# A change to a kernel

A Trainium2 kernel in Tile. Each change is traced through the code before it is run; then its result is given, and at the end why.

## The inputs

From the reference program:

~~~python
D_MODEL = 1024
BATCH = 1
SEQ = 512
DEPTH = 2
HEAD_DIM = 64
GRID_W = 64
BLOCK = 128
NA_HEADS = 8
NA_ROW_K = 8
NA_COL_K = 16
SW_Q_HEADS = 8
SW_KV_HEADS = 2
SW_WINDOW = 128
DIFF_HEADS = 4
N_BRANCH = 3
BRANCH_W = 512
D_FF = 2816
ROPE_THETA = 10000.0
EPS = 1e-6
NEG = -1e30
A_W = NA_HEADS * HEAD_DIM
B_QW = SW_Q_HEADS * HEAD_DIM
B_KVW = SW_KV_HEADS * HEAD_DIM
C_QKW = 2 * DIFF_HEADS * HEAD_DIM
C_VW = DIFF_HEADS * 2 * HEAD_DIM
SPLIT_SIZES = (A_W, A_W, A_W, B_QW, B_KVW, B_KVW, C_QKW, C_QKW, C_VW, N_BRANCH * D_MODEL)
IN_COLS = sum(SPLIT_SIZES)
kernel_name = "hybrid_natten_swa_diffattn_macaron_encoder"
_drawn_inputs = setup_inputs
def setup_inputs(seed: int = 0) -> dict:
    key = jax.random.key(seed)
    ks = jax.random.split(key, 24)
    L, D, F = DEPTH, D_MODEL, D_FF
    def nrm(k, shape, scale):
        return jax.random.normal(k, shape, jnp.float32) * scale
    def gain(k, n):
        return 1.0 + nrm(k, (L, n), 0.05)
    return {
        "x": nrm(ks[0], (BATCH, SEQ, D), 1.0),
        "ffn1_pre_g": gain(ks[1], D),
        "ffn1_w_gu": nrm(ks[2], (L, D, 2 * F), D ** -0.5),
        "ffn1_w_down": nrm(ks[3], (L, F, D), F ** -0.5),
        "ffn1_post_g": gain(ks[4], D),
        "mix_pre_g": gain(ks[5], D),
        "w_in": nrm(ks[6], (L, D, IN_COLS), D ** -0.5),
        "na_rpb": nrm(ks[7], (L, NA_HEADS, 2 * NA_ROW_K - 1, 2 * NA_COL_K - 1), 0.5),
        "sw_sink": nrm(ks[8], (L, SW_Q_HEADS), 1.0),
        "diff_lambda_q1": nrm(ks[9], (L, HEAD_DIM), 0.1),
        "diff_lambda_k1": nrm(ks[10], (L, HEAD_DIM), 0.1),
        "diff_lambda_q2": nrm(ks[11], (L, HEAD_DIM), 0.1),
        "diff_lambda_k2": nrm(ks[12], (L, HEAD_DIM), 0.1),
        "diff_subln_g": gain(ks[13], 2 * HEAD_DIM),
        "w_branch": nrm(ks[14], (L, N_BRANCH, BRANCH_W, D), BRANCH_W ** -0.5),
        "b_gate": nrm(ks[15], (L, N_BRANCH, D), 0.1),
        "w_out": nrm(ks[16], (L, D, D), D ** -0.5),
        "mix_post_g": gain(ks[17], D),
        "ffn2_pre_g": gain(ks[18], D),
        "ffn2_w_gu": nrm(ks[19], (L, D, 2 * F), D ** -0.5),
        "ffn2_w_down": nrm(ks[20], (L, F, D), F ** -0.5),
        "ffn2_post_g": gain(ks[21], D),
    }
def setup_inputs(seed=0):
    import zlib
    import numpy as np
    out = dict(_drawn_inputs(seed))
    spreads = {}
    factors = {'sw_sink': 8.0, 'diff_lambda_q1': 2.938, 'ffn2_post_g': 2.669}
    for name, (base, spread) in spreads.items():
        noise = np.random.default_rng([zlib.crc32(name.encode()), seed]).standard_normal(out[name].shape)
        drawn = base * np.exp(spread * noise) if base else spread * noise
        out[name] = __import__('jax').numpy.asarray(drawn.astype(out[name].dtype))
    for name, factor in factors.items():
        out[name] = (out[name] * factor).astype(out[name].dtype)
    return out
~~~

## The kernel

This version passes the check below.

~~~python
import math
from contextlib import ExitStack
import numpy as np
import concourse.bass as bass
import concourse.tile as tile
from concourse import mybir
from concourse._compat import with_exitstack
F32 = mybir.dt.float32
F32R = mybir.dt.float32r
AF = mybir.ActivationFunctionType
ALU = mybir.AluOpType
AX = mybir.AxisListType
P = 128
L = 2
D = 1024
KD = D // P
T = 512
NT = T // P
FF = 2816
KF = FF // P
HALVES = (slice(0, T // 2), slice(T // 2, T))
WHOLE = slice(0, T)
EPS = 1e-6
NEG = -1e30
WB = 8
FIRST = 4
TAIL_FF, TAIL_MIX = 1, 2
NBLOCKS = L * (
    2 * (2 * KF * KD + KF * KD + FIRST * KD + TAIL_FF * KF) + (54 + FIRST) * KD + 3 * 4 * KD + KD * KD + TAIL_MIX * KD
)
NTILES = NBLOCKS // WB
QA, KA, VA, QB, KB, VB, QC, KC, VC, GL = 0, 4, 8, 12, 16, 17, 18, 22, 26, 30
COLS = {}
NCOLS = 0
for _l in range(L):
    for _n, _w in (
        ("ffn1_pre_g", 8),
        ("ffn1_post_g", 8),
        ("mix_pre_g", 8),
        ("mix_post_g", 8),
        ("ffn2_pre_g", 8),
        ("ffn2_post_g", 8),
        ("b_gate", 24),
        ("diff_subln_g", 1),
    ):
        COLS[_n, _l] = NCOLS
        NCOLS += _w
ROWN = ("diff_lambda_q1", "diff_lambda_k1", "diff_lambda_q2", "diff_lambda_k2", "sw_sink")
ROWW = 4 * 64 + 8
RPBW = 80
CONSTW = 384 + 128
TABLEW = 512 + 512 + 512 + 384
def window(i):
    return max(0, i - 1), min(NT, i + 2)
def shape_constants():
    t = np.zeros((P, TABLEW), np.float32)
    d = np.arange(P) % 64
    inv = np.float32(10000.0) ** (-np.arange(0, 64, 2, dtype=np.float32) / np.float32(64))
    ang = np.arange(T, dtype=np.float32)[None, :] * inv[d % 32][:, None]
    t[:, 0:512] = np.cos(ang)
    t[:, 512:1024] = np.sin(ang) * np.where(d < 32, -1.0, 1.0)[:, None]
    at = 1024
    ci = np.arange(P) % 16
    for i, deltas in ((0, (0, 1)), (3, (-1, 0)), (1, (-1, 0, 1))):
        q = 16 * i + ci
        start = np.clip(q - 8, 0, 48)
        for dl in deltas:
            k = 16 * (i + dl) + ci
            ok = (k[None, :] >= start[:, None]) & (k[None, :] < start[:, None] + 16)
            t[:, at : at + P] = np.where(ok, 0.0, NEG)
            at += P
    c = np.zeros((P, CONSTW), np.float32)
    at = 0
    q = np.arange(P)[:, None]
    for dl in (-1, 0, 1):
        k = P * dl + np.arange(P)[None, :]
        c[:, at : at + P] = np.where(np.abs(q - k) <= 128, 0.0, NEG)
        at += P
    c[:, at : at + P] = np.eye(P)
    return t, c
@with_exitstack
def encoder_kernel(ctx: ExitStack, tc: tile.TileContext, order, xT, wts, cols, rows, rpb, consts, tables, out):
    nc = tc.nc
    PSUM = bass.MemoryType.PSUM
    cp = ctx.enter_context(tc.tile_pool(name="cp", bufs=1))
    sb = ctx.enter_context(tc.tile_pool(name="sb", bufs=1))
    ps = ctx.enter_context(tc.tile_pool(name="ps", bufs=1, space=PSUM))
    dr = ctx.enter_context(tc.tile_pool(name="dr", bufs=1, space=bass.MemoryType.DRAM))
    phase = [None]
    BUFS = {"h": 8, "x": 24, "t": 6, "r": 2, "wr": 3, "wh": 3, "wl": 3}
    ABUFS = {"f": {"a": 2 * KF}, "m": {"rr": 3, "tx": 6, "st": 16, "g": 10, "s": 8, "pt": 4}}
    PBUFS = {"mm": 3, "at": 4, "o": 1}
    def open_phase(kind):
        pool = ExitStack()
        phase[0] = (kind, pool.enter_context(tc.tile_pool(name=nm("ph"), bufs=1, reuse_waits="tile")))
        return pool
    serial = [0]
    def nm(s):
        serial[0] += 1
        return f"{s}{serial[0]}"
    def big(tag, dt=F32, shape=(P, T), name="v"):
        if tag in BUFS:
            return sb.tile(list(shape), dt, tag=tag, name=nm(name), bufs=BUFS[tag])
        kind, pool = phase[0]
        return pool.tile(list(shape), dt, tag=tag, name=nm(name), bufs=ABUFS[kind][tag])
    def small(tag, w=4, bufs=4):
        return sb.tile([P, w], F32, tag=tag, name=nm(tag), bufs=bufs)
    def bank(tag):
        return ps.tile([P, T], F32, tag=tag, name=nm(tag), bufs=PBUFS[tag])
    V, A, G, PE = nc.vector, nc.scalar, nc.gpsimd, nc.tensor
    def f(t):
        return t.bitcast(F32)
    cons = cp.tile([P, CONSTW], F32, tag="cons", name="cons")
    colt = cp.tile([P, NCOLS], F32, tag="colt", name="colt")
    rowt = cp.tile([P, L, ROWW], F32, tag="rowt", name="rowt")
    ones = cp.tile([P, P], F32, tag="ones", name="ones")
    half = cp.tile([P, NCOLS], F32, tag="half", name="half")
    nlam = cp.tile([P, L], F32, tag="nlam", name="nlam")
    nsink = cp.tile([P, L, 8], F32, tag="nsink", name="nsink")
    gsub = cp.tile([P, L], F32, tag="gsub", name="gsub")
    eps_t = cp.tile([P, 1], F32, tag="eps", name="eps_t")
    maskB = cons[:, 0:384]
    ident = cons[:, 384:512]
    h = [big("h", name="h") for _ in range(KD)]
    nc.scalar.dma_start(colt, cols)
    nc.scalar.dma_start(cons, consts)
    for hs in HALVES:
        for b in range(KD):
            nc.sync.dma_start(h[b][:, hs], xT[b * P : (b + 1) * P, hs])
    G.memset(ones, 1.0)
    G.memset(eps_t, EPS)
    V.tensor_scalar(out=half, in0=colt, scalar1=0.5, scalar2=None, op0=ALU.mult)
    def col(name, l, b=0, t=None):
        c = COLS[name, l] + b
        return (colt if t is None else t)[:, c : c + 1]
    state = {"raw": None, "tile": None}
    HB = WB // 2
    def wblk(name, l, r, c):
        n = len(order)
        if n % WB == 0:
            raw = sb.tile([P, WB, P], F32, tag="wr", name=nm("wr"), bufs=BUFS["wr"])
            nc.sync.dma_start(raw.rearrange("p a b -> p (a b)"), wts[n // WB])
            state["raw"] = raw
        if n % HB == 0:
            raw = state["raw"][:, n % WB : n % WB + HB, :]
            hi, lo = (
                sb.tile([P, HB, P], F32R, tag=t, name=nm(t), bufs=BUFS[t]) for t in ("wh", "wl")
            )
            A.activation(hi, raw, AF.Copy)
            V.tensor_tensor(out=lo, in0=raw, in1=f(hi), op=ALU.subtract)
            state["tile"] = (hi, lo)
        order.append((name, l, r, c))
        hi, lo = state["tile"]
        return hi[:, n % HB, :], lo[:, n % HB, :]
    def mm3(acc, w, x, start, stop):
        PE.matmul(acc, w[0], x[0], start=start, stop=False)
        PE.matmul(acc, w[0], x[1], start=False, stop=False)
        PE.matmul(acc, w[1], x[0], start=False, stop=stop)
    def dense(blocks, X, tags=("mm",), cs=WHOLE, accs=None):
        accs = accs or [bank(tags[i % len(tags)]) for i in range(len(blocks))]
        n = len(X)
        for k in range(n):
            x = X[k][0][:, cs], X[k][1][:, cs]
            for acc, (name, l, r0, c) in zip(accs, blocks):
                mm3(acc[:, cs], wblk(name, l, r0 + k, c), x, k == 0, k == n - 1)
        return accs
    def dense1(name, l, c, X, r0=0, tag="mm"):
        return dense([(name, l, r0, c)], X, (tag,))[0]
    def split(src, tag="a", scale=None, shape=(P, T)):
        hi = big(tag, F32R, shape, name="hi")
        lo = big(tag, F32R, shape, name="lo")
        if scale is None:
            A.activation(hi, src, AF.Copy)
            V.tensor_tensor(out=lo, in0=src, in1=f(hi), op=ALU.subtract)
        else:
            A.activation(hi, src, AF.Copy, scale=scale)
            V.scalar_tensor_tensor(out=lo, in0=src, scalar=scale, in1=f(hi), op0=ALU.mult, op1=ALU.subtract)
        return hi, lo
    def inv_rms(parts, n, nt, extra=None):
        tot = bank("at")
        for t in range(nt):
            c = slice(t * P, (t + 1) * P)
            for i, sq in enumerate(parts):
                PE.matmul(tot[:, t : t + 1], sq[:, c], ones[:, 0:1], start=i == 0, stop=i == len(parts) - 1)
        ms, r = small("ms"), small("rs")
        if extra is None:
            V.tensor_scalar(out=ms[:, :nt], in0=tot[:, :nt], scalar1=1.0 / n, scalar2=EPS, op0=ALU.mult, op1=ALU.add)
        else:
            V.scalar_tensor_tensor(
                out=ms[:, :nt], in0=tot[:, :nt], scalar=1.0 / n, in1=extra, op0=ALU.mult, op1=ALU.add
            )
        A.activation(r[:, :nt], ms[:, :nt], AF.Sqrt)
        V.reciprocal(out=r[:, :nt], in_=r[:, :nt])
        dg = big("t", name="dg")
        for t in range(nt):
            V.tensor_scalar(
                out=dg[:, t * P : (t + 1) * P], in0=ident, scalar1=r[:, t : t + 1], scalar2=None, op0=ALU.mult
            )
        rep = bank("at")
        PE.matmul(rep[:, : nt * P], ones, dg[:, : nt * P], start=True, stop=True)
        return rep[:, : nt * P], ms
    class Squares:
        def __init__(self):
            self.acc, self.last, self.seen = None, [None, None], []
        def add(self, src, cs=WHOLE, last=False):
            if not last and cs not in self.seen and WHOLE not in self.seen:
                if self.acc is None:
                    self.acc = big("t", name="ss")
                self.seen.append(cs)
                A.activation(self.acc[:, cs], src, AF.Square)
                return
            sq = big("t", name="sq")
            A.activation(sq[:, cs], src, AF.Square)
            if last:
                for i, hs in enumerate(HALVES):
                    if cs == WHOLE or cs == hs:
                        self.last[i] = sq
            else:
                G.tensor_tensor(out=self.acc[:, cs], in0=self.acc[:, cs], in1=sq[:, cs], op=ALU.add)
    def begin(update, gcol, first, X):
        s = Squares()
        accs = None
        for i, hs in enumerate(HALVES):
            update(i)
            for b in range(KD):
                hi, lo = X[b]
                A.activation(hi[:, hs], h[b][:, hs], AF.Copy, scale=gcol(b))
                V.scalar_tensor_tensor(
                    out=lo[:, hs], in0=h[b][:, hs], scalar=gcol(b), in1=f(hi)[:, hs], op0=ALU.mult, op1=ALU.subtract
                )
            for b in range(KD):
                s.add(h[b][:, hs], hs, last=b == KD - 1)
            accs = dense(first, X, ("mm", "at"), hs, accs)
        return accs, s
    def finish_rms(s, want_e2):
        sq = big("t", name="sq")
        for hs, q in zip(HALVES, s.last):
            G.tensor_tensor(out=sq[:, hs], in0=s.acc[:, hs], in1=q[:, hs], op=ALU.add)
        rep, ms = inv_rms([sq], D, NT)
        rB = big("r", name="rB")
        V.tensor_copy(rB, rep)
        e2 = None
        if want_e2:
            e2 = small("e2", NT, 2)
            V.tensor_scalar(out=e2, in0=ms, scalar1=EPS, scalar2=None, op0=ALU.mult)
        return rB, e2
    def fresh():
        return [(big("x", F32R, name="hi"), big("x", F32R, name="lo")) for _ in range(KD)]
    def end(name, l, X, group, tail, gcol, e2):
        y = [big("x", name="y") for _ in range(KD)]
        s = Squares()
        def take(b, acc, cs):
            V.tensor_scalar(out=y[b][:, cs], in0=acc[:, cs], scalar1=gcol(b), scalar2=None, op0=ALU.mult)
            s.add(acc[:, cs], cs, last=b == KD - 1)
        for m in range(0, KD - tail, group):
            n = min(group, KD - tail - m)
            for b, acc in enumerate(dense([(name, l, 0, m + i) for i in range(n)], X, ("mm", "at"))):
                take(m + b, acc, WHOLE)
        def scales(i):
            hs = HALVES[i]
            extra = e2[:, 2 * i : 2 * i + 2] if e2 is not None else None
            return inv_rms([s.acc[:, hs], s.last[i][:, hs]], D, 2, extra)[0]
        def part(i):
            for m in range(KD - tail, KD):
                acc = dense([(name, l, 0, m)], X, ("mm",) if m % 2 else ("at",), HALVES[i])[0]
                take(m, acc, HALVES[i])
        part(0)
        reps = [scales(0)]
        part(1)
        def update(i):
            hs = HALVES[i]
            if i == 1:
                reps.append(scales(1))
            for b in range(KD):
                V.tensor_tensor(out=y[b][:, hs], in0=y[b][:, hs], in1=reps[i], op=ALU.mult)
                G.tensor_tensor(out=h[b][:, hs], in0=h[b][:, hs], in1=y[b][:, hs], op=ALU.add)
        return update
    def ffn(l, which, update):
        gu, dn = f"ffn{which}_w_gu", f"ffn{which}_w_down"
        X = fresh()
        firsts = [(gu, l, 0, 0), (gu, l, 0, 1), (gu, l, 0, KF), (gu, l, 0, KF + 1)]
        (g0, g1, u0, u1), s = begin(update, lambda b: col(f"ffn{which}_pre_g", l, b), firsts, X)
        rB, e2 = finish_rms(s, True)
        act = []
        def finish(pg, pu):
            t = big("t", name="t")
            V.tensor_tensor(out=t, in0=pg, in1=rB, op=ALU.mult)
            A.activation(t, t, AF.Silu)
            V.tensor_tensor(out=t, in0=t, in1=pu, op=ALU.mult)
            act.append(split(t, "a"))
        finish(g0, u0)
        finish(g1, u1)
        for m in range(2, KF):
            finish(dense1(gu, l, m, X), dense1(gu, l, KF + m, X, tag="at"))
        return end(dn, l, act, 2, TAIL_FF, lambda b: col(f"ffn{which}_post_g", l, b, half), e2)
    def perm(ap):
        return ap.rearrange("p (r j c) -> p j r c", r=8, j=4)
    def natural(ap):
        return ap.rearrange("p (j r c) -> p j r c", r=8, j=4)
    def stacks(x, both):
        hi, lo = split(x, "tx")
        res = []
        for s in range(2):
            own = slice(64 * s, 64 * s + 64)
            st = big("st", F32R, name="st")
            nc.sync.dma_start(f(st)[0:64], f(hi)[own])
            nc.sync.dma_start(f(st)[64:128], f(lo)[own])
            sw = None
            if both:
                sw = big("st", F32R, name="sw")
                nc.sync.dma_start(f(sw)[0:64], f(lo)[own])
                nc.sync.dma_start(f(sw)[64:128], f(hi)[own])
            res.append((st, sw))
        return res
    def turn(x, heads):
        tp = bank("at")
        for b in range(NT):
            PE.transpose(tp[:, b * P : (b + 1) * P], x[:, b * P : (b + 1) * P], ident)
        if heads == 2:
            v = [big("st", F32R, (P, 2, 2, P), name="v") for _ in range(2)]
            for g in range(2):
                src = tp[:, g * 256 : g * 256 + 256].rearrange("p (b h d) -> p b h d", b=2, h=2)
                vv = v[g].rearrange("p b h (e d) -> p b h e d", e=2)
                A.activation(vv[:, :, :, 0, :], src, AF.Copy)
                V.tensor_tensor(out=vv[:, :, :, 1, :], in0=src, in1=f(v[g]).rearrange("p b h (e d) -> p b h e d", e=2)[:, :, :, 0, :], op=ALU.subtract)
            return lambda j, s: v[j // 2][:, j % 2, s, :]
        return split(tp, "st")
    def softmax_pv(sq, sk, vof, bias, scale, sink, odst, oview):
        ss, nmx = [], small("nmx")
        for i in range(NT):
            j0, j1 = window(i)
            n = (j1 - j0) * P
            sp = bank("at")[:, :n]
            qs = sq[0][:, i * P : (i + 1) * P]
            PE.matmul(sp, qs, sk[0][:, j0 * P : j1 * P], start=True, stop=False)
            PE.matmul(sp, qs, sk[1][:, j0 * P : j1 * P], start=False, stop=True)
            s = big("s", shape=(P, 3 * P), name="s")[:, :n]
            V.tensor_tensor_reduce(
                out=s, in0=sp, in1=bias(i), scale=-1.0, scalar=3e38, op0=ALU.add, op1=ALU.min,
                accum_out=nmx[:, i : i + 1],
            )
            ss.append(s)
        if sink is not None:
            V.tensor_scalar(out=nmx, in0=nmx, scalar1=scale, scalar2=sink[1], op0=ALU.mult, op1=ALU.min)
        l = small("l")
        for i in range(NT):
            A.activation(ss[i], ss[i], AF.Exp, scale=-scale, bias=nmx[:, i : i + 1], accum_out=l[:, i : i + 1])
        if sink is not None:
            es = small("es")
            A.activation(es, nmx, AF.Exp, bias=sink[0])
            V.tensor_tensor(out=l, in0=l, in1=es, op=ALU.add)
        V.reciprocal(out=l, in_=l)
        for i in range(NT):
            V.tensor_scalar(out=ss[i], in0=ss[i], scalar1=l[:, i : i + 1], scalar2=None, op0=ALU.mult)
        op = bank("o")
        for j in range(NT):
            i0, i1 = window(j)
            n = (i1 - i0) * P
            tp = bank("at")[:, :n]
            for i in range(i0, i1):
                c = (j - window(i)[0]) * P
                PE.transpose(tp[:, (i - i0) * P : (i - i0 + 1) * P], ss[i][:, c : c + P], ident)
            hi, lo = split(tp, "pt", shape=(P, n))
            o = op[:, i0 * P : i1 * P]
            PE.matmul(o, vof(j), hi, start=j == 0, stop=False, skip_group_check=True)
            PE.matmul(o, vof(j), lo, start=False, stop=j == NT - 1, skip_group_check=True)
        t = big("t", shape=(64, T), name="ot")
        A.activation(t, op[64:128, :], AF.Copy)
        V.tensor_tensor(out=odst, in0=oview(op[0:64, :]), in1=oview(t), op=ALU.add)
    def rope(acc, cosR, sinR):
        raw = big("tx", name="raw")
        A.activation(raw, acc, AF.Copy)
        sh = big("tx", name="sh")
        for q in range(4):
            o = q ^ 1
            nc.sync.dma_start(sh[32 * q : 32 * q + 32], raw[32 * o : 32 * o + 32])
        x = big("tx", name="x")
        V.tensor_tensor(out=x, in0=acc, in1=cosR, op=ALU.mult)
        G.tensor_tensor(out=sh, in0=sh, in1=sinR, op=ALU.mult)
        V.tensor_tensor(out=x, in0=x, in1=sh, op=ALU.add)
        return x
    def mixer(l, update):
        w = "w_in"
        X = fresh()
        firsts = [(w, l, 0, QA), (w, l, 0, QA + 1), (w, l, 0, KA), (w, l, 0, KA + 1)]
        (q0, q1, k0, k1), s = begin(update, lambda b: col("mix_pre_g", l, b), firsts, X)
        rB, _ = finish_rms(s, False)
        kept = [dr.tile([P, T], F32, tag="kept", name=nm("kept"), bufs=KD) for _ in range(KD)]
        for b in range(KD):
            nc.sync.dma_start(kept[b], h[b])
        rB8 = big("rr", name="rB8")
        cosR = big("rr", name="cosR")
        sinR = big("rr", name="sinR")
        G.tensor_scalar(out=rB8, in0=rB, scalar1=0.125, scalar2=None, op0=ALU.mult)
        masks = {}
        for dst, c0, tag in ((cosR, 0, "tx"), (sinR, 512, "tx")):
            tab = big(tag, name="tab")
            nc.sync.dma_start(tab, tables[:, c0 : c0 + T])
            G.tensor_tensor(out=dst, in0=tab, in1=rB, op=ALU.mult)
        for c0, n in ((0, 512), (512, 384)):
            m = big("g", name="mask")
            nc.sync.dma_start(m[:, :n], tables[:, 1024 + c0 : 1024 + c0 + n])
            for b in range(0, n, P):
                masks[(c0 + b) // P] = m[:, b:]
        def biases(hd):
            raw = big("g", shape=(P, 8, 48), name="braw")
            for r in range(8):
                src = bass.AP(rpb.tensor, ((l * 8 + hd) * 15 + 7 - r) * RPBW, [[1, 16], [RPBW, 8], [1, 48]])
                nc.sync.dma_start(raw[16 * r : 16 * r + 16], src)
            edge = big("g", name="bedge")
            mid = big("g", shape=(P, 3 * P), name="bmid")
            def put(dst, m0, d0, nd):
                src = raw[:, :, 0:48]
                (ps0, pn), _, _ = src.ap
                V.tensor_tensor(
                    out=dst.rearrange("p (d r c) -> p d r c", r=8, c=16),
                    in0=bass.AP(src.tensor, src.offset + 47 - 16 * d0, [[ps0, pn], [-16, nd], [48, 8], [-1, 16]]),
                    in1=masks[m0][:, : nd * P].rearrange("p (d r c) -> p d r c", r=8, c=16),
                    op=ALU.add,
                )
            put(edge[:, 0:256], 0, 1, 2)
            put(edge[:, 256:512], 2, 0, 2)
            put(mid, 4, 0, 3)
            return lambda i: edge[:, 0:256] if i == 0 else edge[:, 256:512] if i == NT - 1 else mid
        def scaled(acc, r, p):
            x = big("tx", name="x")
            if p:
                V.tensor_tensor(out=natural(x), in0=perm(acc), in1=perm(r), op=ALU.mult)
            else:
                V.tensor_tensor(out=x, in0=acc, in1=r, op=ALU.mult)
            return x
        OT = {}
        def qkv_a(q, k, v):
            sq, sk = stacks(scaled(q, rB8, True), False), stacks(scaled(k, rB, True), True)
            return sq, sk, turn(scaled(v, rB, True), 2)
        def attn_a(p, sq, sk, vof):
            o = big("t", name="o")
            for s in range(2):
                softmax_pv(
                    sq[s], sk[s], lambda j, s=s: vof(j, s), biases(2 * p + s), 1.0, None,
                    perm(o[64 * s : 64 * s + 64, :]), natural,
                )
            OT["a", p] = split(o, "h")
        def bias_b(i):
            return maskB[:, P:] if i == 0 else maskB[:, : 2 * P] if i == NT - 1 else maskB
        def attn_b(p, sq, skb, vofb):
            o = big("t", name="o")
            for s in range(2):
                hd = 2 * p + s
                kv = hd // 4
                softmax_pv(
                    sq[s], skb[kv], lambda j, kv=kv: vofb(j, kv), bias_b, 0.125,
                    (rowt[:, l, 256 + hd : 257 + hd], nsink[:, l, hd : hd + 1]),
                    o[64 * s : 64 * s + 64, :], lambda ap: ap,
                )
            OT["b", p] = split(o, "x")
        oc, totc = [], []
        def attn_c(sq, sk, v):
            vh, vl = v
            aa = []
            for i in range(NT):
                pm = []
                lc = small("lc", 2)
                nm2 = small("nm2", 2)
                for s in range(2):
                    sp = bank("at")
                    qs = sq[s][0][:, i * P : (i + 1) * P]
                    PE.matmul(sp, qs, sk[s][0], start=True, stop=False)
                    PE.matmul(sp, qs, sk[s][1], start=False, stop=True)
                    V.tensor_reduce(out=nm2[:, s : s + 1], in_=sp, axis=AX.X, op=ALU.max)
                    V.tensor_scalar(
                        out=nm2[:, s : s + 1], in0=nm2[:, s : s + 1], scalar1=-0.125, scalar2=None, op0=ALU.mult
                    )
                    e = big("s", name="e")
                    A.activation(
                        e, sp, AF.Exp, scale=0.125, bias=nm2[:, s : s + 1], accum_out=lc[:, s : s + 1]
                    )
                    pm.append(e)
                V.reciprocal(out=lc, in_=lc)
                V.tensor_scalar(
                    out=pm[1], in0=pm[1], scalar1=lc[:, 1:2], scalar2=nlam[:, l : l + 1], op0=ALU.mult, op1=ALU.mult
                )
                V.scalar_tensor_tensor(
                    out=pm[0], in0=pm[0], scalar=lc[:, 0:1], in1=pm[1], op0=ALU.mult, op1=ALU.add
                )
                aa.append(pm[0])
            op = bank("o")
            for j in range(NT):
                tp = bank("at")
                for i in range(NT):
                    PE.transpose(tp[:, i * P : (i + 1) * P], aa[i][:, j * P : (j + 1) * P], ident)
                hi, lo = split(tp, "pt")
                js = slice(j * P, (j + 1) * P)
                PE.matmul(op, vh[:, js], hi, start=j == 0, stop=False)
                PE.matmul(op, vh[:, js], lo, start=False, stop=False)
                PE.matmul(op, vl[:, js], hi, start=False, stop=j == NT - 1)
            o = big("h", name="oc")
            V.tensor_copy(o, op)
            oc.append(o)
            sqt = big("t", name="sqt")
            A.activation(sqt, op, AF.Square)
            tot = bank("at")
            for t in range(NT):
                PE.matmul(tot[:, t : t + 1], sqt[:, t * P : (t + 1) * P], ones[:, 0:1], start=True, stop=True)
            ms = small("msc")
            V.tensor_scalar(out=ms, in0=tot[:, :NT], scalar1=1.0 / P, scalar2=EPS, op0=ALU.mult, op1=ALU.add)
            totc.append(ms)
        gate, merged = {}, [None] * KD
        def gates(n, *ms):
            for m in ms:
                pg = dense1(w, l, GL + n * KD + m, X)
                t = big("g", name="gate")
                V.tensor_tensor(out=t, in0=pg, in1=rB, op=ALU.mult)
                A.activation(t, t, AF.Tanh, scale=0.5, bias=col("b_gate", l, n * KD + m, half))
                gate[n, m] = t
        def combine(n, key, *ms):
            for m in ms:
                py = dense1("w_branch", l, m, [OT[key, k] for k in range(4)], r0=n * 4)
                t = gate.pop((n, m))
                V.scalar_tensor_tensor(out=t, in0=t, scalar=1.0, in1=py, op0=ALU.add, op1=ALU.mult)
                if n == 0:
                    merged[m] = t
                else:
                    G.tensor_tensor(out=merged[m], in0=merged[m], in1=t, op=ALU.add)
        def unit(n, key, *ms):
            for m in ms:
                gates(n, m)
                combine(n, key, m)
        def qkv_b(c):
            return stacks(rope(dense1(w, l, c, X), cosR, sinR), c == KB)
        def qkv_c(hd):
            sq = stacks(rope(dense1(w, l, QC + hd, X), cosR, sinR), False)
            sk = stacks(rope(dense1(w, l, KC + hd, X), cosR, sinR), True)
            return sq, sk, turn(scaled(dense1(w, l, VC + hd, X), rB, False), 1)
        a0 = qkv_a(q0, k0, dense1(w, l, VA, X))
        a1 = qkv_a(q1, k1, dense1(w, l, VA + 1, X))
        attn_a(0, *a0)
        a2 = qkv_a(*[dense1(w, l, c + 2, X) for c in (QA, KA, VA)])
        attn_a(1, *a1)
        a3 = qkv_a(*[dense1(w, l, c + 3, X) for c in (QA, KA, VA)])
        attn_a(2, *a2)
        skb = qkv_b(KB)
        vofb = turn(scaled(dense1(w, l, VB, X), rB, False), 2)
        b0 = qkv_b(QB)
        attn_a(3, *a3)
        b1 = qkv_b(QB + 1)
        attn_b(0, b0, skb, vofb)
        unit(0, "a", 0, 1)
        b2 = qkv_b(QB + 2)
        unit(0, "a", 2, 3)
        attn_b(1, b1, skb, vofb)
        unit(0, "a", 4, 5)
        b3 = qkv_b(QB + 3)
        unit(0, "a", 6, 7)
        attn_b(2, b2, skb, vofb)
        c0 = qkv_c(0)
        attn_b(3, b3, skb, vofb)
        c1 = qkv_c(1)
        attn_c(*c0)
        unit(1, "b", 0, 1, 2)
        c2 = qkv_c(2)
        attn_c(*c1)
        unit(1, "b", 3, 4, 5)
        c3 = qkv_c(3)
        attn_c(*c2)
        unit(1, "b", 6, 7)
        attn_c(*c3)
        gates(2, 0, 1, 2)
        for hd in range(4):
            A.activation(totc[hd], totc[hd], AF.Sqrt)
            V.reciprocal(out=totc[hd], in_=totc[hd])
            dg = big("t", name="dg")
            for t in range(NT):
                V.tensor_scalar(
                    out=dg[:, t * P : (t + 1) * P], in0=ident, scalar1=totc[hd][:, t : t + 1], scalar2=None, op0=ALU.mult
                )
            rep = bank("at")
            PE.matmul(rep, ones, dg, start=True, stop=True)
            V.scalar_tensor_tensor(
                out=oc[hd], in0=oc[hd], scalar=gsub[:, l : l + 1], in1=rep, op0=ALU.mult, op1=ALU.mult
            )
            OT["c", hd] = split(oc[hd], "x")
        combine(2, "c", 0, 1, 2)
        unit(2, "c", *range(3, KD))
        for b in range(KD):
            h[b] = big("h", name="h")
            nc.sync.dma_start(h[b], kept[b])
        M = [split(merged[m], "st", 0.5) for m in range(KD)]
        return end("w_out", l, M, 3, TAIL_MIX, lambda b: col("mix_post_g", l, b), None)
    def prepare():
        nc.sync.dma_start(rowt.rearrange("p a b -> p (a b)"), rows.partition_broadcast(P))
        for l in range(L):
            lam_init = 0.8 - 0.6 * math.exp(-0.3 * l)
            e = small("lam", 2, 2)
            for i in range(2):
                pr = small("lampr", 64, 2)
                V.tensor_tensor(out=pr, in0=rowt[:, l, 128 * i : 128 * i + 64], in1=rowt[:, l, 128 * i + 64 : 128 * i + 128], op=ALU.mult)
                V.tensor_reduce(out=e[:, i : i + 1], in_=pr, axis=AX.X, op=ALU.add)
            A.activation(e, e, AF.Exp)
            V.tensor_tensor(out=nlam[:, l : l + 1], in0=e[:, 1:2], in1=e[:, 0:1], op=ALU.subtract)
            V.tensor_scalar(out=nlam[:, l : l + 1], in0=nlam[:, l : l + 1], scalar1=-lam_init, scalar2=None, op0=ALU.add)
            V.tensor_scalar(out=nsink[:, l, :], in0=rowt[:, l, 256:264], scalar1=-1.0, scalar2=None, op0=ALU.mult)
            V.tensor_scalar(
                out=gsub[:, l : l + 1], in0=col("diff_subln_g", l), scalar1=1.0 - lam_init, scalar2=None, op0=ALU.mult
            )
    def update(i):
        pass
    for l in range(L):
        with open_phase("f"):
            update = ffn(l, 1, update)
        if l == 0:
            prepare()
        with open_phase("m"):
            update = mixer(l, update)
        with open_phase("f"):
            update = ffn(l, 2, update)
    for i, hs in enumerate(HALVES):
        update(i)
        for b in range(KD):
            nc.sync.dma_start(out[b * P : (b + 1) * P, hs], h[b][:, hs])
    assert len(order) == NBLOCKS, (len(order), NBLOCKS)
def build(order):
    import concourse.bacc as bacc
    nc = bacc.Bacc("TRN2", target_bir_lowering=False, num_devices=1)
    shapes = {
        "xT": (D, T),
        "wts": (NTILES, P, WB * P),
        "cols": (P, NCOLS),
        "rows": (L * ROWW,),
        "rpb": (L * 8 * 15 * RPBW,),
        "consts": (P, CONSTW),
        "tables": (P, TABLEW),
    }
    args = [nc.dram_tensor(f"in_{n}_dram", s, F32, kind="ExternalInput").ap() for n, s in shapes.items()]
    args.append(nc.dram_tensor("out_0_dram", (D, T), F32, kind="ExternalOutput").ap())
    with tile.TileContext(nc) as tc:
        encoder_kernel(tc, order, *args)
    return nc
def layout(order, inputs):
    a = {n: np.asarray(v) for n, v in inputs.items()}
    wts = np.empty((NTILES, P, WB, P), np.float32)
    for i, (name, l, r, c) in enumerate(order):
        m = a[name][l]
        m = m.reshape(-1, m.shape[-1])
        wts[i // WB, :, i % WB, :] = m[r * P : (r + 1) * P, c * P : (c + 1) * P]
    cols = np.empty((P, NCOLS), np.float32)
    for (n, l), c in COLS.items():
        v = a[n][l].reshape(-1, P)
        cols[:, c : c + len(v)] = v.T
    rows = np.concatenate([a[n][l].reshape(-1) for l in range(L) for n in ROWN])
    rpb = np.zeros((L, 8, 15, RPBW), np.float32)
    rpb[..., 16 : 16 + 31] = a["na_rpb"][..., ::-1]
    tables, consts = shape_constants()
    return {
        "in_xT_dram": np.ascontiguousarray(a["x"].reshape(T, D).T),
        "in_wts_dram": wts.reshape(NTILES, P, WB * P),
        "in_cols_dram": cols,
        "in_rows_dram": np.ascontiguousarray(rows),
        "in_rpb_dram": rpb.reshape(-1),
        "in_consts_dram": consts,
        "in_tables_dram": tables,
    }
def kernel(**inputs):
    from concourse.bass_utils import run_bass_kernel_spmd
    order = []
    nc = build(order)
    r = run_bass_kernel_spmd(nc, [layout(order, inputs)], core_ids=[0])
    return np.ascontiguousarray(r.results[0]["out_0_dram"].T).reshape(1, T, D)
~~~

## The check

Each version is built for the chip and then run in the instruction-level simulator with its race detector on. The run must end, and the outputs must be finite and agree with the reference within bounds. A version can fail by a data race, a semaphore race, a deadlock, NaN or inf, wrong values, a read of memory that it has not written, or a refusal by the build. The simulator fills memory that was never written with NaN and refuses most reads of bytes that still belong to an earlier tile. Tile gives a tile its slot at its first write; tiles of one tag take their slots in the order in which the code first writes them, while other ready work may be reordered; a deadlock over slots is found when the kernel is built.

## Change 1, to the kernel above

~~~diff
--- before.py
+++ after.py
@@ -23,10 +23,9 @@
 EPS = 1e-6
 NEG = -1e30
 WB = 8
-FIRST = 4
 TAIL_FF, TAIL_MIX = 1, 2
 NBLOCKS = L * (
-    2 * (2 * KF * KD + KF * KD + FIRST * KD + TAIL_FF * KF) + (54 + FIRST) * KD + 3 * 4 * KD + KD * KD + TAIL_MIX * KD
+    2 * (2 * KF * KD + KF * KD + TAIL_FF * KF) + 54 * KD + 3 * 4 * KD + KD * KD + TAIL_MIX * KD
 )
 NTILES = NBLOCKS // WB
 QA, KA, VA, QB, KB, VB, QC, KC, VC, GL = 0, 4, 8, 12, 16, 17, 18, 22, 26, 30
@@ -87,8 +86,8 @@
     ps = ctx.enter_context(tc.tile_pool(name="ps", bufs=1, space=PSUM))
     dr = ctx.enter_context(tc.tile_pool(name="dr", bufs=1, space=bass.MemoryType.DRAM))
     phase = [None]
-    BUFS = {"h": 8, "x": 24, "t": 6, "r": 2, "wr": 3, "wh": 3, "wl": 3}
-    ABUFS = {"f": {"a": 2 * KF}, "m": {"rr": 3, "tx": 6, "st": 16, "g": 10, "s": 8, "pt": 4}}
+    BUFS = {"h": 8, "x": 24, "t": 6, "r": 2, "wr": 3, "wh": 4, "wl": 4}
+    ABUFS = {"f": {"a": 2 * KF}, "m": {"rr": 3, "tx": 6, "st": 16, "g": 10, "s": 6, "pt": 4}}
     PBUFS = {"mm": 3, "at": 4, "o": 1}
     def open_phase(kind):
         pool = ExitStack()
@@ -156,14 +155,17 @@
         PE.matmul(acc, w[0], x[0], start=start, stop=False)
         PE.matmul(acc, w[0], x[1], start=False, stop=False)
         PE.matmul(acc, w[1], x[0], start=False, stop=stop)
-    def dense(blocks, X, tags=("mm",), cs=WHOLE, accs=None):
+    def dense(blocks, X, tags=("mm",), cs=WHOLE, accs=None, ws=None):
         accs = accs or [bank(tags[i % len(tags)]) for i in range(len(blocks))]
         n = len(X)
+        kept = []
         for k in range(n):
             x = X[k][0][:, cs], X[k][1][:, cs]
-            for acc, (name, l, r0, c) in zip(accs, blocks):
-                mm3(acc[:, cs], wblk(name, l, r0 + k, c), x, k == 0, k == n - 1)
-        return accs
+            for i, (acc, (name, l, r0, c)) in enumerate(zip(accs, blocks)):
+                w = ws[k * len(blocks) + i] if ws else wblk(name, l, r0 + k, c)
+                kept.append(w)
+                mm3(acc[:, cs], w, x, k == 0, k == n - 1)
+        return (accs, kept) if cs == HALVES[0] else accs
     def dense1(name, l, c, X, r0=0, tag="mm"):
         return dense([(name, l, r0, c)], X, (tag,))[0]
     def split(src, tag="a", scale=None, shape=(P, T)):
@@ -200,7 +202,8 @@
         PE.matmul(rep[:, : nt * P], ones, dg[:, : nt * P], start=True, stop=True)
         return rep[:, : nt * P], ms
     class Squares:
-        def __init__(self):
+        def __init__(self, eng):
+            self.eng = eng
             self.acc, self.last, self.seen = None, [None, None], []
         def add(self, src, cs=WHOLE, last=False):
             if not last and cs not in self.seen and WHOLE not in self.seen:
@@ -216,39 +219,40 @@
                     if cs == WHOLE or cs == hs:
                         self.last[i] = sq
             else:
-                G.tensor_tensor(out=self.acc[:, cs], in0=self.acc[:, cs], in1=sq[:, cs], op=ALU.add)
+                self.eng.tensor_tensor(out=self.acc[:, cs], in0=self.acc[:, cs], in1=sq[:, cs], op=ALU.add)
     def begin(update, gcol, first, X):
-        s = Squares()
-        accs = None
+        s = Squares(V)
+        accs = ws = None
         for i, hs in enumerate(HALVES):
-            update(i)
             for b in range(KD):
+                update(i, b)
                 hi, lo = X[b]
                 A.activation(hi[:, hs], h[b][:, hs], AF.Copy, scale=gcol(b))
                 V.scalar_tensor_tensor(
                     out=lo[:, hs], in0=h[b][:, hs], scalar=gcol(b), in1=f(hi)[:, hs], op0=ALU.mult, op1=ALU.subtract
                 )
+            if i == 0:
+                update(1, None)
+                accs, ws = dense(first, X, ("mm", "at"), hs)
+            else:
+                dense(first, X, (), hs, accs, ws)
             for b in range(KD):
                 s.add(h[b][:, hs], hs, last=b == KD - 1)
-            accs = dense(first, X, ("mm", "at"), hs, accs)
         return accs, s
     def finish_rms(s, want_e2):
-        sq = big("t", name="sq")
-        for hs, q in zip(HALVES, s.last):
-            G.tensor_tensor(out=sq[:, hs], in0=s.acc[:, hs], in1=q[:, hs], op=ALU.add)
-        rep, ms = inv_rms([sq], D, NT)
         rB = big("r", name="rB")
-        V.tensor_copy(rB, rep)
-        e2 = None
-        if want_e2:
-            e2 = small("e2", NT, 2)
-            V.tensor_scalar(out=e2, in0=ms, scalar1=EPS, scalar2=None, op0=ALU.mult)
+        e2 = small("e2", NT, 2) if want_e2 else None
+        for i, hs in enumerate(HALVES):
+            rep, ms = inv_rms([s.acc[:, hs], s.last[i][:, hs]], D, 2)
+            V.tensor_copy(rB[:, hs], rep)
+            if want_e2:
+                V.tensor_scalar(out=e2[:, 2 * i : 2 * i + 2], in0=ms[:, :2], scalar1=EPS, scalar2=None, op0=ALU.mult)
         return rB, e2
     def fresh():
         return [(big("x", F32R, name="hi"), big("x", F32R, name="lo")) for _ in range(KD)]
     def end(name, l, X, group, tail, gcol, e2):
         y = [big("x", name="y") for _ in range(KD)]
-        s = Squares()
+        s = Squares(G)
         def take(b, acc, cs):
             V.tensor_scalar(out=y[b][:, cs], in0=acc[:, cs], scalar1=gcol(b), scalar2=None, op0=ALU.mult)
             s.add(acc[:, cs], cs, last=b == KD - 1)
@@ -262,24 +266,25 @@
             return inv_rms([s.acc[:, hs], s.last[i][:, hs]], D, 2, extra)[0]
         def part(i):
             for m in range(KD - tail, KD):
-                acc = dense([(name, l, 0, m)], X, ("mm",) if m % 2 else ("at",), HALVES[i])[0]
+                acc = dense([(name, l, 0, m)], X, ("mm",) if m % 2 else ("at",), HALVES[i])
+                acc = acc[0][0] if i == 0 else acc[0]
                 take(m, acc, HALVES[i])
         part(0)
         reps = [scales(0)]
         part(1)
-        def update(i):
+        def update(i, b):
             hs = HALVES[i]
-            if i == 1:
+            if b is None:
                 reps.append(scales(1))
-            for b in range(KD):
-                V.tensor_tensor(out=y[b][:, hs], in0=y[b][:, hs], in1=reps[i], op=ALU.mult)
-                G.tensor_tensor(out=h[b][:, hs], in0=h[b][:, hs], in1=y[b][:, hs], op=ALU.add)
+                return
+            V.tensor_tensor(out=y[b][:, hs], in0=y[b][:, hs], in1=reps[i], op=ALU.mult)
+            G.tensor_tensor(out=h[b][:, hs], in0=h[b][:, hs], in1=y[b][:, hs], op=ALU.add)
         return update
     def ffn(l, which, update):
         gu, dn = f"ffn{which}_w_gu", f"ffn{which}_w_down"
         X = fresh()
-        firsts = [(gu, l, 0, 0), (gu, l, 0, 1), (gu, l, 0, KF), (gu, l, 0, KF + 1)]
-        (g0, g1, u0, u1), s = begin(update, lambda b: col(f"ffn{which}_pre_g", l, b), firsts, X)
+        firsts = [(gu, l, 0, 0), (gu, l, 0, KF)]
+        (g0, u0), s = begin(update, lambda b: col(f"ffn{which}_pre_g", l, b), firsts, X)
         rB, e2 = finish_rms(s, True)
         act = []
         def finish(pg, pu):
@@ -289,8 +294,7 @@
             V.tensor_tensor(out=t, in0=t, in1=pu, op=ALU.mult)
             act.append(split(t, "a"))
         finish(g0, u0)
-        finish(g1, u1)
-        for m in range(2, KF):
+        for m in range(1, KF):
             finish(dense1(gu, l, m, X), dense1(gu, l, KF + m, X, tag="at"))
         return end(dn, l, act, 2, TAIL_FF, lambda b: col(f"ffn{which}_post_g", l, b, half), e2)
     def perm(ap):
@@ -382,8 +386,8 @@
     def mixer(l, update):
         w = "w_in"
         X = fresh()
-        firsts = [(w, l, 0, QA), (w, l, 0, QA + 1), (w, l, 0, KA), (w, l, 0, KA + 1)]
-        (q0, q1, k0, k1), s = begin(update, lambda b: col("mix_pre_g", l, b), firsts, X)
+        firsts = [(w, l, 0, QA), (w, l, 0, KA)]
+        (q0, k0), s = begin(update, lambda b: col("mix_pre_g", l, b), firsts, X)
         rB, _ = finish_rms(s, False)
         kept = [dr.tile([P, T], F32, tag="kept", name=nm("kept"), bufs=KD) for _ in range(KD)]
         for b in range(KD):
@@ -533,7 +537,7 @@
             sk = stacks(rope(dense1(w, l, KC + hd, X), cosR, sinR), True)
             return sq, sk, turn(scaled(dense1(w, l, VC + hd, X), rB, False), 1)
         a0 = qkv_a(q0, k0, dense1(w, l, VA, X))
-        a1 = qkv_a(q1, k1, dense1(w, l, VA + 1, X))
+        a1 = qkv_a(*[dense1(w, l, c + 1, X) for c in (QA, KA, VA)])
         attn_a(0, *a0)
         a2 = qkv_a(*[dense1(w, l, c + 2, X) for c in (QA, KA, VA)])
         attn_a(1, *a1)
@@ -603,7 +607,7 @@
             V.tensor_scalar(
                 out=gsub[:, l : l + 1], in0=col("diff_subln_g", l), scalar1=1.0 - lam_init, scalar2=None, op0=ALU.mult
             )
-    def update(i):
+    def update(i, b):
         pass
     for l in range(L):
         with open_phase("f"):
@@ -614,9 +618,10 @@
             update = mixer(l, update)
         with open_phase("f"):
             update = ffn(l, 2, update)
+    update(1, None)
     for i, hs in enumerate(HALVES):
-        update(i)
         for b in range(KD):
+            update(i, b)
             nc.sync.dma_start(out[b * P : (b + 1) * P, hs], h[b][:, hs])
     assert len(order) == NBLOCKS, (len(order), NBLOCKS)
 def build(order):
~~~

### Trace

1. Hunks in order.
 - `FIRST` goes; `NBLOCKS` loses its terms.
 - Tags `wh`/`wl` grow from 3 to 4 slots; mixer tag `s` shrinks from 8 to 6.
 - `dense` gains `ws`, keeps a list `kept`, and returns a pair when `cs == HALVES[0]`.
 - `Squares` takes an engine.
 - `begin` interleaves `update(i, b)`, calls `update(1, None)` after the first half's splits, and reuses the first half's weight tiles in the second half.
 - `finish_rms` works per half and fills `rB` and `e2` by half.
 - `end.part` unpacks the pair; `update` takes a block index.
 - `ffn` and `mixer` open with two blocks instead of four; `q1`/`k1` move to `a1`.
 - The final loop follows the new `update` protocol.

2. Weight count. One ffn takes 2·8 = 16 blocks in `begin` (half 1 calls no `wblk`), then 21·16 = 336, so 352. `end` with tail 1 takes 7·22 = 154, plus 22 in `part(0)` and 22 in `part(1)`, so 198. Total: 550. The mixer has 54·8 + 96 + 64 + 16 = 608. Per layer 2·550 + 608 = 1708; for two layers 3416, which equals the new `NBLOCKS`, and 3416/8 = 427 exactly. The assertion and `NTILES` agree.

3. The return shape of `dense`. `begin` at i = 0 unpacks `accs, ws`; at i = 1 it ignores the result, having passed `accs`, so the empty tags tuple is never indexed. `part` unpacks `acc[0][0]` only for i = 0. `dense1` uses `WHOLE`, which equals neither half. The shapes are consistent.

4. Do the reused weights keep their slots? `wblk` makes a new `hi, lo` pair each time `n % HB == 0`, with HB = 4. `begin` gathers 16 blocks that stay in use until half 1's matmuls. Aligned, they span 4 pairs, exactly the 4 slots; misaligned, they span 5. The start offset decides.
 - First ffn: start n = 0. Pairs begin at 0, 4, 8, 12. Four live pairs in four slots: it fits. The next pair, n = 16, comes after half 1 in the code and can wait for pair 0's last use.
 - Layer 0 mixer: start n = 550. 550 = 4·137 + 2, so `state["tile"]` still holds the pair begun at 548, whose last two entries are blocks 550 and 551. The blocks 550 to 565 lie in pairs 548, 552, 556, 560 and 564. That is five pairs.

5. The mixer's half 0 by hand.
 - k = 0: blocks 550, 551 from pair 548.
 - k = 1: 552, 553 and k = 2: 554, 555 from pair 552.
 - Middle, k = 3 and 4: 556 to 559 from pair 556.
 - k = 5 and 6: 560 to 563 from pair 560.
 - k = 7: 564, 565. At n = 564, `564 % 4 == 0`, so `sb.tile([P, HB, P], F32R, tag=t, ...)` asks for a fifth `wh` and a fifth `wl`, first written by `A.activation(hi, raw, AF.Copy)`.
 The four slots hold 548, 552, 556 and 560. Every one of them has entries in `kept`, read again in half 1 by `w = ws[k * len(blocks) + i] if ws else ...`. The earliest possible release is pair 548, after half 1's k = 0 matmuls.

6. Could half 1's k = 0 matmuls run before half 0's k = 7, and so free pair 548? Both write the same accumulator bank: `mm3(acc[:, cs], ...)` with `acc` the bank from half 0, only in other columns. Tile tracks PSUM by bank and gives two TensorE instructions on one bank their queue order, which is code order: half 0's k = 7 comes first. The order is also needed for the values. Half 1's k = 0 carries `start=True`, which by the Trainium skill's PSUM page clears the written bits of the whole 2 KiB bank in the written quadrants; run before half 0's k = 7, it would make that matmul overwrite its partial sum. So the early route is not open.

7. The cycle is therefore: write of pair 564 → needs release of pair 548 → needs half 1's matmuls on blocks 550 and 551 → queued behind half 0's k = 7 matmuls on the same banks → need pair 564. No other slot can free: pairs 552, 556 and 560 are read even later in half 1. Nothing in the timing alters this, and the same arithmetic holds for `wl`. The second ffn starts at 550 + 608 = 1158, remainder 2 again, so it would meet the same cycle.

8. The shrunken `s` tag. In `softmax_pv` four tiles are live. In `attn_c`, `aa` keeps `pm[0]` while `pm[1]` dies after `scalar_tensor_tensor`; at i = 3 three old tiles and two new are live, five of six, with slots taken from a free pool. It fits.

9. The `at` banks at the boundary. `reps[0]`, the two banks of `scales(1)`, and the second accumulator make four of four; `reps[0]` is read by `update(0, b)`, written before. That fits. In `finish_rms` the open accumulator leaves three for each tot/rep pair.

10. Order of `reps`. `begin` calls `update(1, None)` before any `update(1, b)`, and the tail calls it before its loop, so `reps[1]` exists. Layer 0's first `update` accepts both arguments and does nothing. `s.last[i]` is set at b = 7 of each half, and `s.acc` is filled in both halves through `seen`, before `finish_rms` reads them.

11. Engine legality. `Squares(V)` adds SBUF to SBUF on VectorE; `Squares(G)` adds on GPSIMD, with both operands `big("t")` SBUF tiles. `rB[:, hs]` is written in both halves from PSUM by `V.tensor_copy`. Nothing is refused here.

12. Weighing. The values and operands examined hold up; the fault is the slot count. Four `wh`/`wl` slots suffice only when `begin` starts on a multiple of four, and the first mixer starts at 550. The cycle is certain on every schedule that keeps queue order in a bank, and is expected to surface while the kernel is built, as a deadlock over slots, before any value is compared.

Verdict before the run: it deadlocks (chance of passing: 4 in 100).

### Result

The version deadlocked.

~~~text
DeadlockException: Deadlock detected!
Tile wh577_3059 (needed by I-3061, InstActivation from kernel.py::148) is waiting for a slot of tag 'wh' of pool 'sb' (bufs=4); all of that tag's slots are held by wh536_2894, wh570_3009, wh572_3025, wh575_3043.
Tile wr649_3375 (needed by I-3376, InstDMACopy from kernel.py::141) is waiting for a slot of tag 'wr' of pool 'sb' (bufs=3); all of that tag's slots are held by wr574_3041, wr621_3262, wr643_3340.
Tile bmid797_3906 (needed by I-3909, InstTensorTensor from kernel.py::419) is waiting for a slot of tag 'g' of pool 'ph545' (bufs=10); all of that tag's slots are held by bedge678_3491, bedge705_3578, bedge769_3818, bedge796_3905, bmid679_3492, bmid706_3579, bmid770_3819, braw795_3896, mask618_3251, mask619_3253.
If the tiles on a line above must be live at the same time, raise bufs= for their tag or give some of them another tag.
  line 671, in kernel: nc = build(order)
  line 641, in build: with tile.TileContext(nc) as tc:
~~~

## Trying a fix

Steps 4 to 7 found it: wh577 is pair 564; holders wh536, wh570, wh572, wh575 are pairs 548, 552, 556, 560. A repair must start every 16-block opening on a multiple of `HB`; `TAIL_FF = 2` does so, because each ffn then takes 572 blocks, without extra SBUF slots.

~~~diff
--- before.py
+++ after.py
@@ -24,5 +24,5 @@
 NEG = -1e30
 WB = 8
-TAIL_FF, TAIL_MIX = 1, 2
+TAIL_FF, TAIL_MIX = 2, 2
 NBLOCKS = L * (
     2 * (2 * KF * KD + KF * KD + TAIL_FF * KF) + 54 * KD + 3 * 4 * KD + KD * KD + TAIL_MIX * KD
~~~

An ffn takes 352 + 132 + 88 = 572 blocks, so `begin` starts at 0, 572, 1180, 1752, 2324 and 2932, all multiples of 4: four pairs fit four slots. The total, 3504, is 438 whole tiles and equals `NBLOCKS`. The ffn tail now takes an `at` bank as well, as the mixer's tail already does. Reuse stays; no SBUF is added. The remaining risk is a fault beyond the first mixer that the deadlock hid. Chance of passing: 84 in 100.

The patched version passed the check.

The pass confirms that starts at multiples of four fit four slots and that, with `TAIL_FF = 2`, the check finds no other failure; the patched version was not run on a chip. The patch cures the fault. It gives up 22 blocks per ffn, 88 in all, now streamed twice. "A repair must start" is too strong: a fifth `wh` and `wl` slot would also hold five pairs, given SBUF room. `begin` itself still does not enforce alignment.

## Why change 1 failed

The rule comes from the message and the code: a tag has `bufs` slots, and a slot is freed only after its tile's last reader. Before the change, `begin` called `wblk` afresh in each half, so all of a pair's readers came in the code before those of any later pair, and no start offset could close this cycle. With `ws` kept over both halves, the start offset decides.

On a chip. The build stops while the instructions are being ordered, so no program exists and nothing reaches a chip.

The trace in hindsight. Steps 4 to 7 decided it, and the message bears them out. Step 2's counts recount to 550, 608, 1708, 3416 and 427. Step 7's second case, 1158 with remainder 2, is right by arithmetic but was not run, since the build stopped first; in the patched version that ffn starts at 1180, a multiple of four. The build stopped on leaving the `with tile.TileContext(nc)` block, after the kernel's Python code had run but before any value was compared, so the slot counts of steps 8 and 9 and the values stayed unsettled; the patched version's pass supports steps 8 to 11 for the check. One clause of step 5 is loose: `A.activation(hi, raw, AF.Copy)` first writes only the fifth `wh`, while the fifth `wl` is first written by `V.tensor_tensor(out=lo, ...)`. This changes nothing in the cycle.

To carry over. When a change keeps streamed tiles alive across two passes, count the tiles touched from the real start index, remainder included, at every call, and compare that with the tag's slots. A first call starting at 0 can fit while a later one, starting mid-tile, needs one more.
